# A change to a kernel

A Trainium2 kernel in Tile. Each change is traced through the code before it is run; then its result is given, and at the end why.

## The inputs

From the reference program:

~~~python
D_MODEL = 1024
BATCH = 1
SEQ = 256
DEPTH = 2
N_MIXERS = 2
N_HEADS = 8
HEAD_DIM = D_MODEL // N_HEADS
ATTN_WIDTH = N_HEADS * HEAD_DIM
BLOCK = 256
TOPK_BLOCKS = 3
QUERY_CHUNK = 32
CONV_WIDTH = 3
D_FF = int(math.ceil((8 * D_MODEL / 3) / 256) * 256)
N_ATTN_LAYERS = (DEPTH + 1) // 2
N_CONV_LAYERS = DEPTH // 2
EPS = 1e-6
kernel_name = "hybrid_moba_shortconv_adaln"
_drawn_inputs = setup_inputs
def setup_inputs(seed: int = 0) -> dict:
    key = jax.random.key(seed)
    ks = jax.random.split(key, 16)
    f32 = jnp.float32
    nrm = lambda k, shape, s: (jax.random.normal(k, shape, f32) * s)
    return {
        "x": nrm(ks[0], (BATCH, SEQ, D_MODEL), 1.0),
        "c": nrm(ks[1], (BATCH, D_MODEL), 1.0),
        "w_ada": nrm(ks[2], (DEPTH, D_MODEL, 6 * D_MODEL), 0.5 * D_MODEL ** -0.5),
        "b_ada": nrm(ks[3], (DEPTH, 6 * D_MODEL), 0.02),
        "norm_mix": 1.0 + nrm(ks[4], (DEPTH, D_MODEL), 0.02),
        "norm_ffn": 1.0 + nrm(ks[5], (DEPTH, D_MODEL), 0.02),
        "w_qkv": nrm(ks[6], (N_ATTN_LAYERS, D_MODEL, 3 * ATTN_WIDTH), D_MODEL ** -0.5),
        "w_o": nrm(ks[7], (N_ATTN_LAYERS, ATTN_WIDTH, D_MODEL), ATTN_WIDTH ** -0.5),
        "q_gain": 1.0 + nrm(ks[8], (N_ATTN_LAYERS, HEAD_DIM), 0.02),
        "k_gain": 1.0 + nrm(ks[9], (N_ATTN_LAYERS, HEAD_DIM), 0.02),
        "w_in": nrm(ks[10], (N_CONV_LAYERS, D_MODEL, 3 * D_MODEL), D_MODEL ** -0.5),
        "conv_w": nrm(ks[11], (N_CONV_LAYERS, CONV_WIDTH, D_MODEL), CONV_WIDTH ** -0.5),
        "w_out": nrm(ks[12], (N_CONV_LAYERS, D_MODEL, D_MODEL), D_MODEL ** -0.5),
        "w_gate_up": nrm(ks[13], (DEPTH, D_MODEL, 2 * D_FF), D_MODEL ** -0.5),
        "w_down": nrm(ks[14], (DEPTH, D_FF, D_MODEL), D_FF ** -0.5),
    }
def setup_inputs(seed=0):
    import zlib
    import numpy as np
    out = dict(_drawn_inputs(seed))
    spreads = {}
    factors = {'norm_mix': 4.619, 'norm_ffn': 6.491, 'q_gain': 8.0, 'k_gain': 8.0}
    for name, (base, spread) in spreads.items():
        noise = np.random.default_rng([zlib.crc32(name.encode()), seed]).standard_normal(out[name].shape)
        drawn = base * np.exp(spread * noise) if base else spread * noise
        out[name] = __import__('jax').numpy.asarray(drawn.astype(out[name].dtype))
    for name, factor in factors.items():
        out[name] = (out[name] * factor).astype(out[name].dtype)
    return out
~~~

## The kernel

This version passes the check below.

~~~python
from contextlib import ExitStack
import concourse.bass as bass
import concourse.tile as tile
from concourse import mybir
from concourse._compat import with_exitstack
from concourse.masks import make_identity
F32 = mybir.dt.float32
F32R = mybir.dt.float32r
BF16 = mybir.dt.bfloat16
AF = mybir.ActivationFunctionType
ALU = mybir.AluOpType
AX = mybir.AxisListType
P = 128
S = 256
D = 1024
KD = D // P
H = 8
HD = 128
DEPTH = 2
D_FF = 2816
KF = D_FF // P
CW = 256
EPS = 1e-6
MASKED = -1e30
SH_M, SC_M, G_M, SH_F, SC_F, G_F = range(6)
@with_exitstack
def trunk_kernel(ctx: ExitStack, tc: tile.TileContext, x, c, w_ada, b_ada, norm_mix, norm_ffn, w_qkv, w_o,
                 q_gain, k_gain, w_in, conv_w, w_out, w_gate_up, w_down, out):
    nc = tc.nc
    const = ctx.enter_context(tc.tile_pool(name="const", bufs=1))
    wpool = ctx.enter_context(tc.tile_pool(name="wpool", bufs=1))
    act = ctx.enter_context(tc.tile_pool(name="act", bufs=1))
    tmp = ctx.enter_context(tc.tile_pool(name="tmp", bufs=2))
    psum = ctx.enter_context(tc.tile_pool(name="psum", bufs=1, space=bass.MemoryType.PSUM))
    def ps_gemm(name):
        return psum.tile([P, 2, CW], F32, tag="gemm", name=name, bufs=4)
    def ps_misc(name):
        return psum.tile([P, 512], F32, tag="misc", name=name, bufs=2)
    def ps_alt2(name):
        return psum.tile([P, 2, CW], F32, tag="alt", name=name, bufs=2)
    def ps_alt(name):
        return psum.tile([P, 512], F32, tag="alt", name=name, bufs=2)
    crow = const.tile([KD, P], F32, name="crow")
    nc.sync.dma_start(crow, c[0].rearrange("(j p) -> j p", p=P))
    ident = const.tile([P, P], F32, name="ident")
    make_identity(nc, ident)
    one = const.tile([P, 1], F32, name="one")
    nc.vector.memset(one, 1.0)
    one_b = const.tile([P, 1], BF16, name="one_b")
    nc.vector.memset(one_b, 1.0)
    inv_d = const.tile([P, 1], F32, name="inv_d")
    nc.vector.memset(inv_d, 1.0 / D)
    eps = const.tile([P, 1], F32, name="eps")
    nc.vector.memset(eps, EPS)
    causal = const.tile([P, P], F32, name="causal")
    nc.gpsimd.memset(causal, 0.0)
    nc.gpsimd.affine_select(out=causal, in_=causal, pattern=[[-1, P]], compare_op=ALU.is_ge, fill=MASKED, base=0,
                            channel_multiplier=1)
    mask_r = const.tile([P, P], F32R, name="mask_r")
    ident_r = const.tile([P, P], F32R, name="ident_r")
    def columns(dst, rows, n):
        ps = ps_misc("cols_ps")
        nc.tensor.transpose(ps[:, :n], rows[:n], ident[:n, :n])
        nc.vector.tensor_copy(dst, ps[:, :n])
    c_ps = ps_misc("c_ps")
    nc.tensor.transpose(c_ps[:, :KD], crow, ident[:KD, :KD])
    sc = const.tile([P, KD], F32, name="sc")
    nc.scalar.activation(sc, c_ps[:, :KD], AF.Silu)
    def load(src, nk, ncol, name):
        wf = wpool.tile([P, 8, CW], F32, tag="wf", name=name, bufs=5)
        flat = wf.rearrange("p k c -> p (k c)")[:, :nk * ncol].rearrange("p (k c) -> p k c", c=ncol)
        nc.sync.dma_start(flat, src.rearrange("(k p) c -> p k c", p=P))
        return flat
    def prep(src, nk, name):
        wf = load(src, nk, CW, "wf_" + name)
        wh = wpool.tile([P, 8, CW], F32R, tag="wh", name="wh_" + name, bufs=3)
        wl = wpool.tile([P, 8, CW], F32R, tag="wl", name="wl_" + name, bufs=3)
        split_w(wf, wh, wl, nk)
        return wh, wl
    def split_w(wf, wh, wl, nk):
        half = nk // 2
        for a, b in ((0, half), (half, nk)):
            nc.scalar.activation(wh[:, a:b], wf[:, a:b], AF.Copy)
            nc.vector.tensor_sub(wl[:, a:b], wf[:, a:b], wh[:, a:b].bitcast(F32))
    mod = const.tile([P, DEPTH * 48], F32, name="mod")
    acc_of = {}
    late, gets = [], [0]
    def ada_piece(l, part, i):
        w = load(w_ada[l, i * 256:(i + 1) * 256, part * D:(part + 1) * D], 2, D, f"wa_{l}_{part}_{i}")
        if i == 0:
            acc_of[l, part] = tmp.tile([P, D], F32, tag="acc", name=f"acc_{l}_{part}", bufs=1)
        acc = acc_of[l, part]
        for kk in range(2):
            k = 2 * i + kk
            if k == 0:
                nc.vector.tensor_scalar(acc, w[:, kk], sc[:, k:k + 1], None, op0=ALU.mult)
            else:
                nc.vector.scalar_tensor_tensor(acc, w[:, kk], sc[:, k:k + 1], acc, op0=ALU.mult, op1=ALU.add)
        if i == 3:
            parts = [tmp.tile([P, D], BF16, tag=f"part{n}", name=f"part{n}_{l}_{part}", bufs=1) for n in range(3)]
            for n, p in enumerate(parts):
                if n < 2:
                    nc.scalar.activation(p, acc, AF.Copy)
                    nc.vector.tensor_sub(acc if n == 0 else parts[2], acc, p)
            late.append((gets[0], l, part, parts))
    def ada_end(l, part, parts):
        ps = ps_misc(f"mod_ps_{l}_{part}")
        for j in range(KD):
            for n, p in enumerate(parts):
                nc.tensor.matmul(ps[:, j:j + 1], p[:, j * P:(j + 1) * P], one_b, start=n == 0, stop=n == 2)
        col = l * 48 + part * KD
        nc.vector.tensor_add(mod[:, col:col + KD], ps[:, :KD], b_cols[:, col:col + KD])
        if part in (SC_M, SC_F):
            g = v_cols[:, (0 if part == SC_M else 16) + l * KD:][:, :KD]
            nc.vector.scalar_tensor_tensor(mod[:, col:col + KD], mod[:, col:col + KD], 1.0, g,
                                           op0=ALU.add, op1=ALU.mult)
    def ada_ends(age=0):
        while late and gets[0] - late[0][0] >= age:
            ada_end(*late.pop(0)[1:])
    def mcol(l, part, k):
        i = l * 48 + part * KD + k
        return mod[:, i:i + 1]
    def ada_block(part, b):
        return load(w_ada[0, :, part * D + b * CW:][:, :CW], KD, CW, f"wa0_{part}_{b}")
    first = ada_block(SC_M, 0)
    brow = const.tile([DEPTH * 48, P], F32, name="brow")
    nc.sync.dma_start(brow, b_ada.rearrange("l (j p) -> (l j) p", p=P))
    vrow = const.tile([58, P], F32, name="vrow")
    nc.sync.dma_start(vrow[0:16], norm_mix.rearrange("l (j p) -> (l j) p", p=P))
    nc.sync.dma_start(vrow[16:32], norm_ffn.rearrange("l (j p) -> (l j) p", p=P))
    nc.sync.dma_start(vrow[32:56], conv_w[0].rearrange("w (j p) -> (w j) p", p=P))
    nc.sync.dma_start(vrow[56:57], q_gain)
    nc.sync.dma_start(vrow[57:58], k_gain)
    x_flat = act.tile([P, KD * (S + 2)], F32, tag="zh", name="x_tok")
    x_tok = x_flat[:, :2 * D].rearrange("p (t d) -> p t d", d=D)
    nc.sync.dma_start(x_tok, x[0].rearrange("(t p) d -> p t d", p=P))
    nc.vector.tensor_copy(mask_r, causal)
    nc.vector.tensor_copy(ident_r, ident)
    b_cols = const.tile([P, DEPTH * 48], F32, name="b_cols")
    v_cols = const.tile([P, 58], F32, name="v_cols")
    qg = const.tile([P, 1], F32, name="qg")
    kg = v_cols[:, 57:58]
    def conv_col(j, k):
        return v_cols[:, 32 + j * KD + k:][:, :1]
    chunks = []
    def add(key, src, nk=KD):
        chunks.append(("w", key, src, nk))
    def ada(l, part):
        return [("a", l, part, i) for i in range(4)]
    def mix(adas, ws, skip=0):
        done = 0
        for i, w in enumerate(ws):
            chunks.append(w)
            want = (len(adas) * max(i + 1 - skip, 0)) // (len(ws) - skip)
            chunks.extend(adas[done:want])
            done = want
    def w(key, src, nk=KD):
        return ("w", key, src, nk)
    qkv = []
    for n, t in ((1, "k"), (2, "v")):
        for j in range(4):
            qkv.append(w((t, j), w_qkv[0][:, n * D + j * CW:][:, :CW]))
    mix(ada(0, G_M) + ada(0, SC_F), qkv)
    mix(ada(0, SH_F), [w(("o", j), w_o[0][:, j * CW:][:, :CW]) for j in range(4)])
    def ffn_chunks(l):
        gu, dn = [], []
        for j in range(KF // 2):
            gu.append(w(("g", l, j), w_gate_up[l][:, j * CW:][:, :CW]))
            gu.append(w(("u", l, j), w_gate_up[l][:, D_FF + j * CW:][:, :CW]))
        for j in range(4):
            for i, (a, n) in enumerate(((0, 8), (8, 8), (16, 6))):
                dn.append(w(("d", l, j, i), w_down[l][a * P:(a + n) * P, j * CW:(j + 1) * CW], n))
        return gu, dn
    gu, dn = ffn_chunks(0)
    mix(ada(0, G_F) + ada(1, SH_M) + ada(1, SC_M), gu, 4)
    mix(ada(1, G_M) + ada(1, SC_F), dn)
    cin = []
    for j in range(4):
        for n, t in ((1, "cg"), (2, "cu"), (0, "cb")):
            cin.append(w((t, j), w_in[0][:, n * D + j * CW:][:, :CW]))
    mix(ada(1, SH_F), cin)
    mix([], [w(("co", j), w_out[0][:, j * CW:][:, :CW]) for j in range(4)])
    gu, dn = ffn_chunks(1)
    mix(ada(1, G_F), gu, 4)
    mix([], dn)
    ready = {}
    pos = [0]
    order = [i for i, ch in enumerate(chunks) if ch[0] == "w"]
    place = {chunks[i][1]: n for n, i in enumerate(order)}
    AHEAD = 2
    def produce(upto):
        while pos[0] < len(chunks) and pos[0] <= upto:
            ch = chunks[pos[0]]
            if ch[0] == "a":
                ada_piece(*ch[1:])
            else:
                ready[ch[1]] = prep(ch[2], ch[3], "_".join(map(str, ch[1])))
            pos[0] += 1
    def get(key):
        n = place[key]
        ada_ends(1)
        gets[0] += 1
        produce(order[min(n + AHEAD, len(order) - 1)])
        return ready.pop(key)
    def mm3(ps, lhs, rhs, first, last):
        (ah, al), (bh, bl) = lhs, rhs
        nc.tensor.matmul(ps, ah, bh, start=first, stop=False, skip_group_check=True)
        nc.tensor.matmul(ps, ah, bl, start=False, stop=False, skip_group_check=True)
        nc.tensor.matmul(ps, al, bh, start=False, stop=last, skip_group_check=True)
    def feat_gemm(parts, xs, nk):
        xh, xl = xs
        for k in range(nk):
            for ps, (wh, wl) in parts:
                for o in range(2):
                    cs = slice(o * P, (o + 1) * P)
                    mm3(ps[:, o], (wh[:, k, cs], wl[:, k, cs]), (xh[:, k], xl[:, k]),
                        k == 0 and o == 0, k == nk - 1)
    def tok_gemm(parts, xs, nk, between={}):
        xh, xl = xs
        for k in range(nk):
            for fn, *args in between.get(k, ()):
                fn(*args)
            for ps, (wh, wl) in parts:
                for t in range(2):
                    ts = slice(t * P, (t + 1) * P)
                    mm3(ps[:, t], (xh[:, k, ts], xl[:, k, ts]), (wh[:, k], wl[:, k]),
                        k == 0 and t == 0, k == nk - 1)
    def new_pair(tag, name, nk):
        return (act.tile([P, nk, S], F32R, tag=tag + "h", name=name + "h"),
                act.tile([P, nk, S], F32R, tag=tag + "l", name=name + "l"))
    RAW = KD * (S + 2)
    def wide_pair(name):
        flat = [act.tile([P, RAW], F32R, tag="z" + p, name=name + p) for p in "hl"]
        return (tuple(f[:, :KD * S].rearrange("p (k s) -> p k s", s=S) for f in flat),
                tuple(f.rearrange("p (k s) -> p k s", s=S + 2) for f in flat))
    def raw_in(pair):
        flat = [t.rearrange("p k s -> p (k s)") for t in pair]
        return tuple(f[:, KF * S - RAW:].rearrange("p (k s) -> p k s", s=S + 2) for f in flat)
    xT = act.tile([P, KD, S], F32, name="xT")
    def rstd_rows(r, name):
        ps = ps_misc(name)
        for t in range(2):
            nc.tensor.transpose(ps[:, t * P:(t + 1) * P], r[:, t:t + 1].to_broadcast([P, P]), ident)
        return ps[:, :S]
    def modulated_tile(hs, l, sh, scl, rows, k, name):
        t = tmp.tile([P, S], F32, tag="t", name="t_" + name, bufs=3)
        nc.vector.scalar_tensor_tensor(t, xT[:, k], mcol(l, scl, k), rows, op0=ALU.mult, op1=ALU.mult)
        nc.scalar.activation(hs[0][:, k], t, AF.Identity, bias=mcol(l, sh, k))
        nc.vector.scalar_tensor_tensor(hs[1][:, k], t, mcol(l, sh, k), hs[0][:, k].bitcast(F32),
                                       op0=ALU.add, op1=ALU.subtract)
    def modulated(l, sh, scl, rows, name):
        hs = new_pair("h", name, KD)
        for k in range(KD):
            modulated_tile(hs, l, sh, scl, rows, k, f"{name}_{k}")
        return hs
    class Norm:
        def __init__(self, name, l, sh, scl, raw):
            self.name, self.n, self.l, self.sh, self.scl, self.raw = name, 0, l, sh, scl, raw
        def take(self, k):
            sq = tmp.tile([P, S], F32, tag="sq", name=f"sq_{self.name}_{k}", bufs=2)
            nc.scalar.activation(sq, xT[:, k], AF.Square)
            if self.n == 0:
                self.sum = sq
            elif self.n == 1:
                s = tmp.tile([P, S], F32, tag="ssum", name=f"ss_{self.name}_{k}", bufs=1)
                nc.gpsimd.tensor_tensor(s, self.sum, sq, op=ALU.add)
                self.sum = s
            elif self.n < KD - 1:
                nc.gpsimd.tensor_tensor(self.sum, self.sum, sq, op=ALU.add)
            else:
                self.last = sq
            self.n += 1
            rh, rl = self.raw
            a = mcol(self.l, self.scl, k)
            nc.scalar.activation(rh[:, k, :S], xT[:, k], AF.Copy, scale=a)
            nc.vector.scalar_tensor_tensor(rl[:, k, :S], xT[:, k], a, rh[:, k, :S].bitcast(F32), op0=ALU.mult,
                                           op1=ALU.subtract)
            if k == 5:
                ada_ends()
                i = self.l * 48 + self.sh * KD
                sh = mod[:, i:i + KD].unsqueeze(2).to_broadcast([P, KD, 2])
                nc.scalar.activation(rh[:, :, S:], sh, AF.Copy)
                nc.vector.tensor_sub(rl[:, :, S:], sh, rh[:, :, S:].bitcast(F32))
        def rstd(self):
            ps = ps_misc("ms_" + self.name)
            for t in range(2):
                ts = slice(t * P, (t + 1) * P)
                nc.tensor.matmul(ps[:, t:t + 1], self.sum[:, ts], inv_d, start=True, stop=False)
                nc.tensor.matmul(ps[:, t:t + 1], self.last[:, ts], inv_d, start=False, stop=True)
            sd = tmp.tile([P, 2], F32, tag="sd", name="sd_" + self.name)
            r = tmp.tile([P, 2], F32, tag="rs", name="rs_" + self.name)
            with tc.high_priority(400):
                nc.scalar.activation(sd, ps[:, :2], AF.Sqrt, bias=eps)
                nc.vector.reciprocal(r, sd)
            self.r = r
        def rows(self):
            rows = tmp.tile([P, S], F32, tag="rrow", name="rrow_" + self.name, bufs=1)
            rr = rstd_rows(self.r, "rr_" + self.name)
            with tc.high_priority(400):
                nc.scalar.activation(rows, rr, AF.Copy)
            return rows
    def residual(ps, l, gate, k):
        nc.vector.scalar_tensor_tensor(xT[:, k], ps, mcol(l, gate, k), xT[:, k], op0=ALU.mult, op1=ALU.add)
    def out_proj(keys, xs, l, gate, done, between={}):
        groups = [[0, 1], [2], [3]] if len(keys[0]) == 1 else [[j] for j in range(4)]
        for js in groups:
            pss = {(j, o): psum.tile([P, S], F32, tag="gemm", name=f"op_{keys[j][0][0][0]}_{l}_{j}_{o}", bufs=4)
                   for j in js for o in range(2)}
            base = 0
            total = sum(nk for _, nk in keys[0])
            for i, (_, nk) in enumerate(keys[0]):
                ws = {j: get(keys[j][i][0]) for j in js}
                tiles = [(j, o, k) for j in js for o in range(2) for k in range(nk)]
                if js[0] == 0:
                    tiles.sort(key=lambda t: t[2])
                last = None
                for j, o, k in tiles:
                    if js[0] == 0 and k != last:
                        last = k
                        for fn, *args in between.get(k, ()):
                            fn(*args)
                    wh, wl = ws[j]
                    cs = slice(o * P, (o + 1) * P)
                    mm3(pss[j, o], (wh[:, k, cs], wl[:, k, cs]), (xs[0][:, base + k], xs[1][:, base + k]),
                        base + k == 0, base + k == total - 1)
                base += nk
            for (j, o), ps in pss.items():
                residual(ps, l, gate, 2 * j + o)
                done(2 * j + o)
    def split(dst, k, src, name, psum_src=False):
        nc.scalar.activation(dst[0][:, k], src, AF.Copy)
        nc.vector.tensor_sub(dst[1][:, k], src, dst[0][:, k].bitcast(F32))
    def raw_gemm(keys, norm, name):
        raw = norm.raw
        ada_ends()
        pss = [[psum.tile([P, S + 2], F32, tag="gemm", name=f"raw_{name}_{i}{o}", bufs=4) for o in range(2)]
               for i in range(2)]
        ws = [get(k) for k in keys]
        for k in range(KD):
            if k == 2:
                norm.rstd()
            if k == 4:
                rows = norm.rows()
                with tc.high_priority(400):
                    hs = modulated(norm.l, norm.sh, norm.scl, rows, name)
            for ps, (wh, wl) in zip(pss, ws):
                for o in range(2):
                    cs = slice(o * P, (o + 1) * P)
                    mm3(ps[o], (wh[:, k, cs], wl[:, k, cs]), (raw[0][:, k], raw[1][:, k]), k == 0, k == KD - 1)
        res = []
        for i, tag in enumerate("sa"):
            y = tmp.tile([P, 2, S], F32, tag=tag, name=f"rawy_{name}_{i}")
            b = tmp.tile([P, 2], F32, tag="rawb", name=f"rawb_{name}_{i}")
            for o in range(2):
                nc.vector.tensor_copy(b[:, o:o + 1], pss[i][o][:, S:S + 1])
                nc.vector.tensor_mul(y[:, o], pss[i][o][:, :S], rows)
            res.append((y, b))
        return res[0], res[1], hs
    def ffn(l, norm, av, done):
        for j in range(KF // 2):
            if j == 0:
                (s, bs), (a, ba), hs = raw_gemm([("g", l, j), ("u", l, j)], norm, f"f{l}")
                for o in range(2):
                    nc.scalar.activation(s[:, o], s[:, o], AF.Silu, bias=bs[:, o:o + 1])
                    nc.vector.scalar_tensor_tensor(a[:, o], a[:, o], ba[:, o:o + 1], s[:, o], op0=ALU.add,
                                                   op1=ALU.mult)
            else:
                new = ps_alt2 if j == 1 else ps_gemm
                pg, pu = new(f"pg_{l}_{j}"), new(f"pu_{l}_{j}")
                feat_gemm([(pg, get(("g", l, j)))], hs, KD)
                feat_gemm([(pu, get(("u", l, j)))], hs, KD)
                s = tmp.tile([P, 2, S], F32, tag="s", name=f"s_{l}_{j}")
                nc.scalar.activation(s, pg, AF.Silu)
                a = tmp.tile([P, 2, S], F32, tag="a", name=f"a_{l}_{j}")
                nc.vector.tensor_mul(a, s, pu)
            split(av, slice(2 * j, 2 * j + 2), a, f"{l}_{j}")
        out_proj([[(("d", l, j, i), n) for i, n in enumerate((8, 8, 6))] for j in range(4)], av, l, G_F, done)
    def mod_block(ps, part, b):
        col = part * KD + 2 * b
        m = mod[:, col:col + 2]
        nc.vector.tensor_add(m, ps, b_cols[:, col:col + 2])
        if part == SC_M:
            nc.vector.scalar_tensor_tensor(m, m, 1.0, v_cols[:, 2 * b:2 * b + 2], op0=ALU.add, op1=ALU.mult)
    def shift_products(ps, w, ks):
        for k in ks:
            nc.tensor.matmul(ps[:, :CW], sc[:, k:k + 1].to_broadcast([P, P]), w[:, k], start=k == 0, stop=k == KD - 1)
    def from_rows(ps, part, b):
        cols = tmp.tile([P, 2], F32, tag="mx", name=f"cols_{part}_{b}")
        for o in range(2):
            diag = tmp.tile([P, P], F32, tag="sqh", name=f"diag_{part}_{b}_{o}")
            nc.vector.scalar_tensor_tensor(diag, ps[:, o * P:(o + 1) * P], 1.0, ident, op0=ALU.mult, op1=ALU.mult,
                                           accum_out=cols[:, o:o + 1])
        mod_block(cols, part, b)
    def x_features(b):
        ps = ps_alt(f"xT_ps_{b}")
        for kk in range(2):
            for t in range(2):
                nc.tensor.transpose(ps[:, kk * S + t * P:][:, :P], x_tok[:, t, (2 * b + kk) * P:][:, :P], ident)
        nc.scalar.activation(xT[:, 2 * b:2 * b + 2], ps.rearrange("p (k s) -> p k s", s=S), AF.Copy)
    def normed(b):
        ts = []
        for k in (2 * b, 2 * b + 1):
            t = tmp.tile([P, S], F32, tag="t", name=f"t_m0_{k}", bufs=3)
            nc.vector.scalar_tensor_tensor(t, xT[:, k], mcol(0, SC_M, k), rows0, op0=ALU.mult, op1=ALU.mult)
            ts.append(t)
        return ts
    def q_operands(b, ts, wf):
        wh = wpool.tile([P, 8, CW], F32R, tag="wh", name=f"wh_q_{b}", bufs=3)
        wl = wpool.tile([P, 8, CW], F32R, tag="wl", name=f"wl_q_{b}", bufs=3)
        wv = wf.rearrange("p k (j c) -> p (k j) c", c=CW)
        nc.scalar.activation(wh[:, 0:4], wv[:, 0:4], AF.Copy)
        for k, t in zip((2 * b, 2 * b + 1), ts):
            nc.scalar.activation(hs[0][:, k], t, AF.Identity, bias=mcol(0, SH_M, k))
        nc.scalar.activation(wh[:, 4:8], wv[:, 4:8], AF.Copy)
        nc.vector.tensor_sub(wl[:, 0:4], wv[:, 0:4], wh[:, 0:4].bitcast(F32))
        for k, t in zip((2 * b, 2 * b + 1), ts):
            nc.vector.scalar_tensor_tensor(hs[1][:, k], t, mcol(0, SH_M, k), hs[0][:, k].bitcast(F32),
                                           op0=ALU.add, op1=ALU.subtract)
        nc.vector.tensor_sub(wl[:, 4:8], wv[:, 4:8], wh[:, 4:8].bitcast(F32))
        return wh, wl
    def q_products(k, ops, js):
        wh, wl = ops
        for j in js:
            for t in range(2):
                ts = slice(t * P, (t + 1) * P)
                i = 4 * (k % 2) + j
                mm3(pqs[j][:, t], (hs[0][:, k, ts], hs[1][:, k, ts]), (wh[:, i], wl[:, i]), k == 0 and t == 0,
                    k == KD - 1)
    hs = new_pair("h", "m0", KD)
    pqs = [ps_gemm(f"pq_{j}") for j in range(4)]
    with tc.manual_schedule(engines={mybir.EngineType.PE, mybir.EngineType.DVE, mybir.EngineType.Activation}):
        ps = ps_misc("mod_ps_sc0")
        shift_products(ps, first, range(KD))
        columns(b_cols, brow, DEPTH * 48)
        columns(v_cols, vrow, 58)
        nc.vector.tensor_scalar(qg, v_cols[:, 56:57], HD ** -0.5, None, op0=ALU.mult)
        from_rows(ps, SC_M, 0)
        ssq = const.tile([P, 2], F32, name="ssq0")
        for t in range(2):
            sq = tmp.tile([P, D], F32, tag="acc", name=f"sq0_{t}", bufs=1)
            nc.scalar.activation(sq, x_tok[:, t], AF.Square, accum_out=ssq[:, t:t + 1])
        std = const.tile([P, 2], F32, name="std0")
        nc.scalar.activation(std, ssq, AF.Sqrt, bias=eps, scale=1.0 / D)
        rstd0 = const.tile([P, 2], F32, name="rstd0")
        nc.vector.reciprocal(rstd0, std)
        x_features(0)
        w_sh = ada_block(SH_M, 0)
        wf = load(w_qkv[0][0:CW, 0:D], 2, D, "wf_q_0")
        ps = ps_alt("mod_ps_sh0")
        shift_products(ps, w_sh, range(4))
        rows0 = rstd_rows(rstd0, "rr_0")
        shift_products(ps, w_sh, range(4, KD))
        ts = normed(0)
        from_rows(ps, SH_M, 0)
        ops = q_operands(0, ts, wf)
        for b in range(4):
            if b < 3:
                w_sc, w_sh = ada_block(SC_M, b + 1), ada_block(SH_M, b + 1)
                wf = load(w_qkv[0][(b + 1) * CW:(b + 2) * CW, 0:D], 2, D, f"wf_q_{b + 1}")
                acc = tmp.tile([P, 2, P], F32, tag="t", name=f"acc_sc{b + 1}", bufs=3)
                for k in range(KD):
                    for o in range(2):
                        wo = w_sc[:, k, o * P:(o + 1) * P]
                        if k == 0:
                            nc.vector.tensor_scalar(acc[:, o], wo, sc[:, k:k + 1], None, op0=ALU.mult)
                        else:
                            nc.vector.scalar_tensor_tensor(acc[:, o], wo, sc[:, k:k + 1], acc[:, o], op0=ALU.mult,
                                                           op1=ALU.add)
            q_products(2 * b, ops, range(4))
            if b < 3:
                x_features(b + 1)
                q_products(2 * b + 1, ops, range(0))
                ps, ps_sc = ps_alt(f"mod_ps_sh{b + 1}"), ps_misc(f"mod_ps_sc{b + 1}")
                shift_products(ps, w_sh, range(6))
                for o in range(2):
                    nc.tensor.matmul(ps_sc[:, o:o + 1], acc[:, o], one, start=True, stop=True)
                shift_products(ps, w_sh, range(6, KD))
                q_products(2 * b + 1, ops, range(0, 4))
                mod_block(ps_sc[:, :2], SC_M, b + 1)
                ts = normed(b + 1)
                from_rows(ps, SH_M, b + 1)
                ops = q_operands(b + 1, ts, wf)
            else:
                q_products(2 * b + 1, ops, range(4))
    qT = act.tile([P, 2, H, S], F32, tag="ah", name="qkT")
    vp = act.tile([P, 2 * D + H * 3 * P], F32, tag="al", name="vp")
    v_sb = vp[:, :2 * D].rearrange("p (t d) -> p t d", d=D)
    probs = vp[:, 2 * D:].rearrange("p (h s) -> p h s", s=3 * P)
    rq = const.tile([P, 4, 2, 2], F32, name="rq")
    def tok_rstd(dst, src, name):
        ss = tmp.tile([P, 4], F32, tag="ss", name="ss_" + name)
        for t in range(2):
            for h in range(2):
                sq = tmp.tile([P, HD], F32, tag="sqh", name=f"sqh_{name}_{t}{h}")
                nc.scalar.activation(sq, src[:, t, h * HD:(h + 1) * HD], AF.Square,
                                     accum_out=ss[:, 2 * t + h:2 * t + h + 1])
        sd = tmp.tile([P, 4], F32, tag="sd4", name="sd_" + name)
        nc.scalar.activation(sd, ss, AF.Sqrt, bias=eps, scale=1.0 / HD)
        nc.vector.reciprocal(dst, sd)
    turned, prob = {}, {}
    def to_features(n, j, src):
        name = f"{n}_{j}"
        tk = tmp.tile([P, 2, CW], F32, tag="s", name="tk_" + name)
        if n == 0:
            tok_rstd(rq[:, j].rearrange("p t h -> p (t h)"), src, name)
            nc.scalar.activation(tk, src, AF.Copy)
        else:
            rk = tmp.tile([P, 4], F32, tag="rk", name="rk_" + name)
            tok_rstd(rk, src, name)
            for t in range(2):
                for h in range(2):
                    cs = slice(h * HD, (h + 1) * HD)
                    nc.scalar.activation(tk[:, t, cs], src[:, t, cs], AF.Copy, scale=rk[:, 2 * t + h:2 * t + h + 1])
        turned[n, j] = tk
    def turn(n, j):
        tk = turned.pop((n, j))
        pt = ps_misc(f"pt_{n}_{j}")
        for h in range(2):
            for t in range(2):
                nc.tensor.transpose(pt[:, h * S + t * P:][:, :P], tk[:, t, h * HD:(h + 1) * HD], ident)
        nc.scalar.activation(qT[:, n, 2 * j:2 * j + 2], pt.rearrange("p (h s) -> p h s", s=S), AF.Copy,
                             scale=kg if n else qg)
    def softmax(h):
        q, k = qT[:, 0, h], qT[:, 1, h]
        ps = ps_alt(f"s_{h}")
        nc.tensor.matmul(ps[:, 0:P], q[:, 0:P], k[:, 0:P], start=True, stop=False, skip_group_check=True)
        nc.tensor.matmul(ps[:, P:3 * P], q[:, P:S], k, start=False, stop=False, skip_group_check=True)
        nc.tensor.matmul(ps[:, 0:P], ident_r, mask_r, start=False, stop=True, skip_group_check=True)
        nc.tensor.matmul(ps[:, 2 * P:3 * P], ident_r, mask_r, start=False, stop=True, skip_group_check=True)
        mx = tmp.tile([P, 2], F32, tag="mx", name=f"mx_{h}")
        nb = tmp.tile([P, 2], F32, tag="nb", name=f"nb_{h}")
        sums = tmp.tile([P, 2], F32, tag="sums", name=f"sums_{h}")
        rs = tmp.tile([P, 2], F32, tag="rsm", name=f"rsm_{h}")
        pr = tmp.tile([P, 3 * P], F32, tag="a", name=f"pr_{h}")
        spans = (slice(0, P), slice(P, 3 * P))
        for t, sp in enumerate(spans):
            nc.vector.reduce_max(mx[:, t:t + 1], ps[:, sp], axis=AX.X)
        r = rq[:, h // 2, :, h % 2]
        nc.vector.scalar_tensor_tensor(nb, mx, -1.0, r, op0=ALU.mult, op1=ALU.mult)
        for t, sp in enumerate(spans):
            nc.scalar.activation(pr[:, sp], ps[:, sp], AF.Exp, bias=nb[:, t:t + 1], scale=r[:, t:t + 1],
                                 accum_out=sums[:, t:t + 1])
        nc.vector.reciprocal(rs, sums)
        for t, sp in enumerate(spans):
            nc.vector.tensor_scalar(pr[:, sp], pr[:, sp], rs[:, t:t + 1], None, op0=ALU.mult)
        prob[h] = pr
    def turn_probs(h):
        pr = prob.pop(h)
        pt = ps_misc(f"prt_{h}")
        for i in range(3):
            nc.tensor.transpose(pt[:, i * P:(i + 1) * P], pr[:, i * P:(i + 1) * P], ident)
        nc.scalar.activation(probs[:, h], pt[:, :3 * P], AF.Copy)
    ov, _ = wide_pair("ov")
    def mix_values(h):
        po = ps_misc(f"po_{h}")
        cs = slice(h * HD, (h + 1) * HD)
        nc.tensor.matmul(po[:, :S], v_sb[:, 0, cs], probs[:, h, :S], start=True, stop=False)
        nc.tensor.matmul(po[:, P:S], v_sb[:, 1, cs], probs[:, h, S:], start=False, stop=True)
        split(ov, h, po[:, :S], f"o{h}")
    for j in range(4):
        to_features(0, j, pqs[j])
    plan = {}
    for n, (g, k) in enumerate([[0, 1], [0, 2], [0, 3], [0, 4]]):
        plan.setdefault((g, k), []).append((turn, 0, n))
    for n, (g, k) in enumerate([[1, 3], [2, 3], [3, 3], [4, 3]]):
        plan.setdefault((g, k), []).append((turn, 1, n))
    for n, (g, k) in enumerate([[4, 1], [4, 5], [5, 1], [5, 5], [6, 1], [6, 5], [7, 1], [7, 5]]):
        plan.setdefault((g, k), []).append((turn_probs, n))
    for n, (g, k) in enumerate([[3, 4], [3, 4], [4, 6], [4, 6], [5, 6], [5, 6], [6, 6], [6, 6]]):
        plan.setdefault((g, k), []).append((softmax, n))
    for n, (g, k) in enumerate([[5, 2], [5, 4], [6, 2], [6, 4], [7, 2], [7, 4], [8, 2], [8, 2]]):
        plan.setdefault((g, k), []).append((mix_values, n))
    def between(g):
        return {k: plan[g, k] for k in range(KD) if (g, k) in plan}
    for j in range(4):
        pk = ps_gemm(f"pk_{j}")
        tok_gemm([(pk, get(("k", j)))], hs, KD, between(j))
        to_features(1, j, pk)
    for j in range(4):
        pv = ps_gemm(f"pv_{j}")
        tok_gemm([(pv, get(("v", j)))], hs, KD, between(4 + j))
        nc.scalar.activation(v_sb[:, :, j * CW:(j + 1) * CW], pv, AF.Copy)
    av = new_pair("a", "a0", KF)
    n0 = Norm("n0", 0, SH_F, SC_F, raw_in(av))
    out_proj([[(("o", j), KD)] for j in range(4)], ov, 0, G_M, n0.take, between(8))
    zv, zraw = wide_pair("zv")
    n1 = Norm("n1", 1, SH_M, SC_M, zraw)
    ffn(0, n0, av, n1.take)
    ups = [act.tile([P, 2, S + 2], F32, tag=f"up{i}", name=f"up{i}") for i in range(2)]
    for u in ups:
        nc.vector.memset(u[:, :, 0:2], 0.0)
    for j in range(4):
        up = ups[j % 2]
        if j == 0:
            (cg, bc), (cu, bu), hs = raw_gemm([("cg", j), ("cu", j)], n1, "m1")
            for o in range(2):
                nc.scalar.activation(cg[:, o], cg[:, o], AF.Identity, bias=bc[:, o:o + 1])
                nc.vector.scalar_tensor_tensor(up[:, o, 2:], cu[:, o], bu[:, o:o + 1], cg[:, o], op0=ALU.add,
                                               op1=ALU.mult)
        else:
            pc, pu = ps_gemm(f"pc_{j}"), ps_gemm(f"pu_{j}")
            feat_gemm([(pc, get(("cg", j)))], hs, KD)
            feat_gemm([(pu, get(("cu", j)))], hs, KD)
            cg = tmp.tile([P, 2, S], F32, tag="s", name=f"cg_{j}")
            nc.scalar.activation(cg, pc, AF.Copy)
            with tc.high_priority(400):
                nc.vector.tensor_mul(up[:, :, 2:], cg, pu)
        pb = ps_alt2(f"pb_{j}")
        feat_gemm([(pb, get(("cb", j)))], hs, KD)
        y = tmp.tile([P, 2, S], F32, tag="a", name=f"y_{j}")
        with tc.high_priority(400):
            for o in range(2):
                k = 2 * j + o
                nc.scalar.activation(y[:, o], up[:, o, 0:S], AF.Copy, scale=conv_col(0, k))
            for i in (1, 2):
                for o in range(2):
                    nc.vector.scalar_tensor_tensor(y[:, o], up[:, o, i:i + S], conv_col(i, 2 * j + o), y[:, o],
                                                   op0=ALU.mult, op1=ALU.add)
        z = tmp.tile([P, 2, S], F32, tag="s", name=f"z_{j}")
        with tc.high_priority(400):
            nc.vector.tensor_mul(z, y, pb)
            split(zv, slice(2 * j, 2 * j + 2), z, f"z{j}")
    av = new_pair("a", "a1", KF)
    n2 = Norm("n2", 1, SH_F, SC_F, raw_in(av))
    out_proj([[(("co", j), KD)] for j in range(4)], zv, 1, G_M, n2.take)
    of = out[0].rearrange("(t p) d -> p t d", p=P)
    o_sb = {}
    def store(k):
        ps = ps_misc(f"out_ps_{k}")
        for t in range(2):
            nc.tensor.transpose(ps[:, t * P:(t + 1) * P], xT[:, k, t * P:(t + 1) * P], ident)
        j, o = divmod(k, 2)
        if o == 0:
            o_sb[j] = tmp.tile([P, 2, 2 * P], F32, tag="s", name=f"osb_{j}")
        nc.scalar.activation(o_sb[j][:, :, o * P:(o + 1) * P], ps[:, :S].rearrange("p (t f) -> p t f", t=2), AF.Copy)
        if j == 3:
            nc.sync.dma_start(of[:, :, k * P:(k + 1) * P], o_sb[j][:, :, o * P:(o + 1) * P])
        elif o == 1:
            nc.sync.dma_start(of[:, :, j * 2 * P:(j + 1) * 2 * P], o_sb[j])
    ffn(1, n2, av, store)
_INS = ["x", "c", "w_ada", "b_ada", "norm_mix", "norm_ffn", "w_qkv", "w_o", "q_gain", "k_gain", "w_in", "conv_w",
        "w_out", "w_gate_up", "w_down"]
_OUTS = [((1, S, D), "float32")]
def kernel(**inputs):
    import numpy as _np
    import concourse.bacc as _bacc
    import concourse.tile as _tile
    from concourse import mybir as _mybir
    from concourse.bass_utils import run_bass_kernel_spmd as _run
    nc = _bacc.Bacc("TRN2", target_bir_lowering=False, num_devices=1)
    arrays, args = {}, []
    for name in _INS:
        a = _np.ascontiguousarray(inputs[name])
        arrays[f"in_{name}_dram"] = a
        args.append(nc.dram_tensor(f"in_{name}_dram", a.shape, _mybir.dt.from_np(a.dtype), kind="ExternalInput").ap())
    for i, (shape, dtype) in enumerate(_OUTS):
        dt = _mybir.dt.from_np(_np.dtype(dtype))
        args.append(nc.dram_tensor(f"out_{i}_dram", shape, dt, kind="ExternalOutput").ap())
    with _tile.TileContext(nc) as tc:
        trunk_kernel(tc, *args)
    r = _run(nc, [arrays], core_ids=[0])
    return r.results[0]["out_0_dram"]
~~~

## The check

Each version is built for the chip and then run in the instruction-level simulator with its race detector on. The run must end, and the outputs must be finite and agree with the reference within bounds. A version can fail by a data race, a semaphore race, a deadlock, NaN or inf, wrong values, a read of memory that it has not written, or a refusal by the build. The simulator fills memory that was never written with NaN and refuses most reads of bytes that still belong to an earlier tile. Tile gives a tile its slot at its first write; tiles of one tag take their slots in the order in which the code first writes them, while other ready work may be reordered; a deadlock over slots is found when the kernel is built.

## Change 1, to the kernel above

~~~diff
--- before.py
+++ after.py
@@ -122,7 +122,12 @@
         return mod[:, i:i + 1]
     def ada_block(part, b):
         return load(w_ada[0, :, part * D + b * CW:][:, :CW], KD, CW, f"wa0_{part}_{b}")
-    first = ada_block(SC_M, 0)
+    def ada_half(part, o):
+        return load(w_ada[0, :, part * D + o * P:][:, :P], KD, P, f"wa0_{part}_0{o}")
+    x_flat = act.tile([P, KD * (S + 2)], F32, tag="zh", name="x_tok")
+    x_tok = x_flat[:, :2 * D].rearrange("p (t d) -> p t d", d=D)
+    nc.sync.dma_start(x_tok, x[0].rearrange("(t p) d -> p t d", p=P))
+    first = {SC_M: [ada_half(SC_M, 0)]}
     brow = const.tile([DEPTH * 48, P], F32, name="brow")
     nc.sync.dma_start(brow, b_ada.rearrange("l (j p) -> (l j) p", p=P))
     vrow = const.tile([58, P], F32, name="vrow")
@@ -131,9 +136,6 @@
     nc.sync.dma_start(vrow[32:56], conv_w[0].rearrange("w (j p) -> (w j) p", p=P))
     nc.sync.dma_start(vrow[56:57], q_gain)
     nc.sync.dma_start(vrow[57:58], k_gain)
-    x_flat = act.tile([P, KD * (S + 2)], F32, tag="zh", name="x_tok")
-    x_tok = x_flat[:, :2 * D].rearrange("p (t d) -> p t d", d=D)
-    nc.sync.dma_start(x_tok, x[0].rearrange("(t p) d -> p t d", p=P))
     nc.vector.tensor_copy(mask_r, causal)
     nc.vector.tensor_copy(ident_r, ident)
     b_cols = const.tile([P, DEPTH * 48], F32, name="b_cols")
@@ -158,10 +160,13 @@
         return ("w", key, src, nk)
     qkv = []
     for n, t in ((1, "k"), (2, "v")):
-        for j in range(4):
+        for j in range(2 if t == "k" else 0, 4):
             qkv.append(w((t, j), w_qkv[0][:, n * D + j * CW:][:, :CW]))
-    mix(ada(0, G_M) + ada(0, SC_F), qkv)
-    mix(ada(0, SH_F), [w(("o", j), w_o[0][:, j * CW:][:, :CW]) for j in range(4)])
+    qkv += [w(("o", j), w_o[0][:, j * CW:][:, :CW]) for j in range(4)]
+    adas = ada(0, G_M) + ada(0, SC_F) + ada(0, SH_F)
+    for i, ch in enumerate(qkv):
+        chunks.append(ch)
+        chunks.extend(a for a, at in zip(adas, (0, 1, 2, 2, 3, 4, 5, 6, 7, 7, 8, 9)) if at == i)
     def ffn_chunks(l):
         gu, dn = [], []
         for j in range(KF // 2):
@@ -375,66 +380,58 @@
                 nc.vector.tensor_mul(a, s, pu)
             split(av, slice(2 * j, 2 * j + 2), a, f"{l}_{j}")
         out_proj([[(("d", l, j, i), n) for i, n in enumerate((8, 8, 6))] for j in range(4)], av, l, G_F, done)
-    def mod_block(ps, part, b):
-        col = part * KD + 2 * b
-        m = mod[:, col:col + 2]
-        nc.vector.tensor_add(m, ps, b_cols[:, col:col + 2])
+    def mod_sums(w, n, name):
+        ps = ps_misc("mod_ps_" + name)
+        for k in range(KD):
+            g = 32 * (k % 4)
+            nc.tensor.matmul(ps[g:g + 32, :n], sc[:, k:k + 1].to_broadcast([P, 32]), w[:, k], start=k < 4, stop=k >= 4,
+                             skip_group_check=True, tile_position=(0, g))
+        y = tmp.tile([P, CW], F32, tag="t", name="mod_y_" + name, bufs=3)
+        nc.vector.tensor_copy(y[:, :n], ps[:, :n])
+        return y
+    def mod_columns(y, part, col, n, name):
+        ps = ps_misc("mod_c_" + name)
+        for o in range(n):
+            nc.tensor.matmul(ps[:, o:o + 1], y[:, o * P:(o + 1) * P], four, start=True, stop=True)
+        c = part * KD + col
+        m = mod[:, c:c + n]
+        nc.vector.tensor_add(m, ps[:, :n], b_cols[:, c:c + n])
         if part == SC_M:
-            nc.vector.scalar_tensor_tensor(m, m, 1.0, v_cols[:, 2 * b:2 * b + 2], op0=ALU.add, op1=ALU.mult)
-    def shift_products(ps, w, ks):
-        for k in ks:
-            nc.tensor.matmul(ps[:, :CW], sc[:, k:k + 1].to_broadcast([P, P]), w[:, k], start=k == 0, stop=k == KD - 1)
-    def from_rows(ps, part, b):
-        cols = tmp.tile([P, 2], F32, tag="mx", name=f"cols_{part}_{b}")
-        for o in range(2):
-            diag = tmp.tile([P, P], F32, tag="sqh", name=f"diag_{part}_{b}_{o}")
-            nc.vector.scalar_tensor_tensor(diag, ps[:, o * P:(o + 1) * P], 1.0, ident, op0=ALU.mult, op1=ALU.mult,
-                                           accum_out=cols[:, o:o + 1])
-        mod_block(cols, part, b)
+            nc.vector.scalar_tensor_tensor(m, m, 1.0, v_cols[:, col:col + n], op0=ALU.add, op1=ALU.mult)
     def x_features(b):
-        ps = ps_alt(f"xT_ps_{b}")
+        ps = ps_misc(f"xT_ps_{b}")
         for kk in range(2):
             for t in range(2):
                 nc.tensor.transpose(ps[:, kk * S + t * P:][:, :P], x_tok[:, t, (2 * b + kk) * P:][:, :P], ident)
         nc.scalar.activation(xT[:, 2 * b:2 * b + 2], ps.rearrange("p (k s) -> p k s", s=S), AF.Copy)
-    def normed(b):
-        ts = []
-        for k in (2 * b, 2 * b + 1):
-            t = tmp.tile([P, S], F32, tag="t", name=f"t_m0_{k}", bufs=3)
-            nc.vector.scalar_tensor_tensor(t, xT[:, k], mcol(0, SC_M, k), rows0, op0=ALU.mult, op1=ALU.mult)
-            ts.append(t)
-        return ts
-    def q_operands(b, ts, wf):
-        wh = wpool.tile([P, 8, CW], F32R, tag="wh", name=f"wh_q_{b}", bufs=3)
-        wl = wpool.tile([P, 8, CW], F32R, tag="wl", name=f"wl_q_{b}", bufs=3)
-        wv = wf.rearrange("p k (j c) -> p (k j) c", c=CW)
-        nc.scalar.activation(wh[:, 0:4], wv[:, 0:4], AF.Copy)
-        for k, t in zip((2 * b, 2 * b + 1), ts):
-            nc.scalar.activation(hs[0][:, k], t, AF.Identity, bias=mcol(0, SH_M, k))
-        nc.scalar.activation(wh[:, 4:8], wv[:, 4:8], AF.Copy)
-        nc.vector.tensor_sub(wl[:, 0:4], wv[:, 0:4], wh[:, 0:4].bitcast(F32))
-        for k, t in zip((2 * b, 2 * b + 1), ts):
-            nc.vector.scalar_tensor_tensor(hs[1][:, k], t, mcol(0, SH_M, k), hs[0][:, k].bitcast(F32),
-                                           op0=ALU.add, op1=ALU.subtract)
-        nc.vector.tensor_sub(wl[:, 4:8], wv[:, 4:8], wh[:, 4:8].bitcast(F32))
-        return wh, wl
-    def q_products(k, ops, js):
-        wh, wl = ops
+    def normed(k):
+        t = tmp.tile([P, S], F32, tag="t", name=f"t_m0_{k}", bufs=3)
+        nc.vector.scalar_tensor_tensor(t, xT[:, k], mcol(0, SC_M, k), rows0, op0=ALU.mult, op1=ALU.mult)
+        return t
+    def h_operand(k, t):
+        nc.scalar.activation(hs[0][:, k], t, AF.Identity, bias=mcol(0, SH_M, k))
+        nc.vector.scalar_tensor_tensor(hs[1][:, k], t, mcol(0, SH_M, k), hs[0][:, k].bitcast(F32),
+                                       op0=ALU.add, op1=ALU.subtract)
+    def w_tiles(name):
+        return (wpool.tile([P, 8, CW], F32R, tag="wh", name="wh_" + name, bufs=3),
+                wpool.tile([P, 8, CW], F32R, tag="wl", name="wl_" + name, bufs=3))
+    def w_part(wf, wh, wl, a, n):
+        wv = wf.rearrange("p k (j c) -> p (k j) c", c=CW)[:, :n]
+        nc.scalar.activation(wh[:, a:a + n], wv, AF.Copy)
+        nc.vector.tensor_sub(wl[:, a:a + n], wv, wh[:, a:a + n].bitcast(F32))
+    def first_products(k, ops, js):
         for j in js:
+            wh, wl = ops[j // 4]
+            i = 4 * (k % 2) + j if j < 4 else 2 * (k % 2) + j - 4
             for t in range(2):
                 ts = slice(t * P, (t + 1) * P)
-                i = 4 * (k % 2) + j
-                mm3(pqs[j][:, t], (hs[0][:, k, ts], hs[1][:, k, ts]), (wh[:, i], wl[:, i]), k == 0 and t == 0,
+                mm3(accs[j][:, t], (hs[0][:, k, ts], hs[1][:, k, ts]), (wh[:, i], wl[:, i]), k == 0 and t == 0,
                     k == KD - 1)
     hs = new_pair("h", "m0", KD)
-    pqs = [ps_gemm(f"pq_{j}") for j in range(4)]
+    accs = [ps_gemm(f"pq_{j}") for j in range(4)] + [ps_alt2(f"pk_{j}") for j in range(2)]
     with tc.manual_schedule(engines={mybir.EngineType.PE, mybir.EngineType.DVE, mybir.EngineType.Activation}):
-        ps = ps_misc("mod_ps_sc0")
-        shift_products(ps, first, range(KD))
-        columns(b_cols, brow, DEPTH * 48)
-        columns(v_cols, vrow, 58)
-        nc.vector.tensor_scalar(qg, v_cols[:, 56:57], HD ** -0.5, None, op0=ALU.mult)
-        from_rows(ps, SC_M, 0)
+        four = const.tile([P, 1], F32, name="four")
+        nc.vector.reduce_sum(four, ident.rearrange("p (a b) -> p b a", b=32)[:, 0], axis=AX.X)
         ssq = const.tile([P, 2], F32, name="ssq0")
         for t in range(2):
             sq = tmp.tile([P, D], F32, tag="acc", name=f"sq0_{t}", bufs=1)
@@ -444,44 +441,64 @@
         rstd0 = const.tile([P, 2], F32, name="rstd0")
         nc.vector.reciprocal(rstd0, std)
         x_features(0)
-        w_sh = ada_block(SH_M, 0)
-        wf = load(w_qkv[0][0:CW, 0:D], 2, D, "wf_q_0")
-        ps = ps_alt("mod_ps_sh0")
-        shift_products(ps, w_sh, range(4))
-        rows0 = rstd_rows(rstd0, "rr_0")
-        shift_products(ps, w_sh, range(4, KD))
-        ts = normed(0)
-        from_rows(ps, SH_M, 0)
-        ops = q_operands(0, ts, wf)
+        rr0 = rstd_rows(rstd0, "rr_0")
+        rows0 = tmp.tile([P, S], F32, tag="rrow", name="rows0", bufs=1)
+        nc.scalar.activation(rows0, rr0, AF.Copy)
+        columns(b_cols, brow, DEPTH * 48)
+        columns(v_cols, vrow, 58)
+        nc.vector.tensor_scalar(qg, v_cols[:, 56:57], HD ** -0.5, None, op0=ALU.mult)
+        ops = [w_tiles("q_0"), w_tiles("k_0")]
+        for o in range(2):
+            w_sc = first[SC_M][o] if o == 0 else ada_half(SC_M, o)
+            w_sh = ada_half(SH_M, o)
+            wf = load(w_qkv[0][o * P:(o + 1) * P, 0:D], 1, D, f"wf_q_0{o}")
+            y = mod_sums(w_sc, P, f"sc0{o}")
+            mod_columns(y, SC_M, o, 1, f"sc0{o}")
+            t = normed(o)
+            y = mod_sums(w_sh, P, f"sh0{o}")
+            mod_columns(y, SH_M, o, 1, f"sh0{o}")
+            w_part(wf[:, :, :D // 2], *ops[0], 4 * o, 2)
+            h_operand(o, t)
+            w_part(wf[:, :, D // 2:], *ops[0], 4 * o + 2, 2)
+            if o == 0:
+                first_products(0, ops, range(4))
+        wf = load(w_qkv[0][0:CW, D:D + D // 2], 2, D // 2, "wf_k_0")
+        w_part(wf, *ops[1], 0, 4)
         for b in range(4):
             if b < 3:
+                name = b + 1
                 w_sc, w_sh = ada_block(SC_M, b + 1), ada_block(SH_M, b + 1)
-                wf = load(w_qkv[0][(b + 1) * CW:(b + 2) * CW, 0:D], 2, D, f"wf_q_{b + 1}")
-                acc = tmp.tile([P, 2, P], F32, tag="t", name=f"acc_sc{b + 1}", bufs=3)
-                for k in range(KD):
-                    for o in range(2):
-                        wo = w_sc[:, k, o * P:(o + 1) * P]
-                        if k == 0:
-                            nc.vector.tensor_scalar(acc[:, o], wo, sc[:, k:k + 1], None, op0=ALU.mult)
-                        else:
-                            nc.vector.scalar_tensor_tensor(acc[:, o], wo, sc[:, k:k + 1], acc[:, o], op0=ALU.mult,
-                                                           op1=ALU.add)
-            q_products(2 * b, ops, range(4))
+                rs = slice((b + 1) * CW, (b + 2) * CW)
+                wf, wf_k = load(w_qkv[0][rs, 0:D], 2, D, f"wf_q_{b + 1}"), load(w_qkv[0][rs, D:D + D // 2], 2, D // 2, f"wf_k_{b + 1}")
+            if b > 0:
+                first_products(2 * b, ops, range(4))
+            else:
+                first_products(1, ops, range(4))
             if b < 3:
+                y = mod_sums(w_sc, CW, f"sc{name}")
                 x_features(b + 1)
-                q_products(2 * b + 1, ops, range(0))
-                ps, ps_sc = ps_alt(f"mod_ps_sh{b + 1}"), ps_misc(f"mod_ps_sc{b + 1}")
-                shift_products(ps, w_sh, range(6))
-                for o in range(2):
-                    nc.tensor.matmul(ps_sc[:, o:o + 1], acc[:, o], one, start=True, stop=True)
-                shift_products(ps, w_sh, range(6, KD))
-                q_products(2 * b + 1, ops, range(0, 4))
-                mod_block(ps_sc[:, :2], SC_M, b + 1)
-                ts = normed(b + 1)
-                from_rows(ps, SH_M, b + 1)
-                ops = q_operands(b + 1, ts, wf)
+            if b > 0:
+                first_products(2 * b + 1, ops, range(0, 2))
             else:
-                q_products(2 * b + 1, ops, range(4))
+                first_products(0, ops, range(4, 5))
+            if b < 3:
+                mod_columns(y, SC_M, 2 * b + 2, 2, f"sc{name}")
+                ts = [normed(k) for k in (2 * b + 2, 2 * b + 3)]
+            if b > 0:
+                first_products(2 * b + 1, ops, range(2, 4))
+            if b < 3:
+                y = mod_sums(w_sh, CW, f"sh{name}")
+            first_products(2 * b, ops, range(5 if b == 0 else 4, 6))
+            if b < 3:
+                mod_columns(y, SH_M, 2 * b + 2, 2, f"sh{name}")
+            first_products(2 * b + 1, ops, range(4, 6))
+            if b < 3:
+                ops = [w_tiles(f"q_{name}"), w_tiles(f"k_{name}")]
+                w_part(wf[:, 0:1], *ops[0], 0, 4)
+                for k, t in zip((2 * b + 2, 2 * b + 3), ts):
+                    h_operand(k, t)
+                w_part(wf[:, 1:2], *ops[0], 4, 4)
+                w_part(wf_k, *ops[1], 0, 4)
     qT = act.tile([P, 2, H, S], F32, tag="ah", name="qkT")
     vp = act.tile([P, 2 * D + H * 3 * P], F32, tag="al", name="vp")
     v_sb = vp[:, :2 * D].rearrange("p (t d) -> p t d", d=D)
@@ -558,31 +575,33 @@
         nc.tensor.matmul(po[:, P:S], v_sb[:, 1, cs], probs[:, h, S:], start=False, stop=True)
         split(ov, h, po[:, :S], f"o{h}")
     for j in range(4):
-        to_features(0, j, pqs[j])
+        to_features(0, j, accs[j])
+    for j in range(2):
+        to_features(1, j, accs[4 + j])
     plan = {}
     for n, (g, k) in enumerate([[0, 1], [0, 2], [0, 3], [0, 4]]):
         plan.setdefault((g, k), []).append((turn, 0, n))
-    for n, (g, k) in enumerate([[1, 3], [2, 3], [3, 3], [4, 3]]):
+    for n, (g, k) in enumerate([[0, 6], [1, 1], [1, 4], [2, 4]]):
         plan.setdefault((g, k), []).append((turn, 1, n))
-    for n, (g, k) in enumerate([[4, 1], [4, 5], [5, 1], [5, 5], [6, 1], [6, 5], [7, 1], [7, 5]]):
+    for n, (g, k) in enumerate([[3, 0], [3, 1], [3, 6], [3, 7], [4, 4], [4, 5], [5, 2], [5, 3]]):
         plan.setdefault((g, k), []).append((turn_probs, n))
-    for n, (g, k) in enumerate([[3, 4], [3, 4], [4, 6], [4, 6], [5, 6], [5, 6], [6, 6], [6, 6]]):
+    for n, (g, k) in enumerate([[2, 2], [2, 2], [3, 0], [3, 0], [3, 6], [3, 6], [4, 4], [4, 4]]):
         plan.setdefault((g, k), []).append((softmax, n))
-    for n, (g, k) in enumerate([[5, 2], [5, 4], [6, 2], [6, 4], [7, 2], [7, 4], [8, 2], [8, 2]]):
+    for n, (g, k) in enumerate([[3, 4], [3, 6], [4, 2], [4, 6], [5, 2], [5, 6], [6, 2], [6, 2]]):
         plan.setdefault((g, k), []).append((mix_values, n))
     def between(g):
         return {k: plan[g, k] for k in range(KD) if (g, k) in plan}
-    for j in range(4):
+    for j in range(2, 4):
         pk = ps_gemm(f"pk_{j}")
-        tok_gemm([(pk, get(("k", j)))], hs, KD, between(j))
+        tok_gemm([(pk, get(("k", j)))], hs, KD, between(j - 2))
         to_features(1, j, pk)
     for j in range(4):
         pv = ps_gemm(f"pv_{j}")
-        tok_gemm([(pv, get(("v", j)))], hs, KD, between(4 + j))
+        tok_gemm([(pv, get(("v", j)))], hs, KD, between(2 + j))
         nc.scalar.activation(v_sb[:, :, j * CW:(j + 1) * CW], pv, AF.Copy)
     av = new_pair("a", "a0", KF)
     n0 = Norm("n0", 0, SH_F, SC_F, raw_in(av))
-    out_proj([[(("o", j), KD)] for j in range(4)], ov, 0, G_M, n0.take, between(8))
+    out_proj([[(("o", j), KD)] for j in range(4)], ov, 0, G_M, n0.take, between(6))
     zv, zraw = wide_pair("zv")
     n1 = Norm("n1", 1, SH_M, SC_M, zraw)
     ffn(0, n0, av, n1.take)
~~~

### Trace

1. Hunks in order.
   - Hunks 1-2: `ada_half` is added, the `x_tok` load moves up (tag `zh`), and `first` becomes a dict holding one [P,8,128] half (tag `wf`).
   - Hunk 3: chunks `("k",0)` and `("k",1)` are dropped, and 12 ada pieces are placed by an index list.
   - Hunk 4: `mod_sums` and `mod_columns` (tags `misc`, `t`) replace `shift_products` and `from_rows`; `x_features` moves from `alt` to `misc`; `w_part` and `first_products` are new; `accs` holds four `gemm` and two `alt` banks.
   - Hunks 4-5: the manual block is rebuilt with `four`, with `rows0` in tag `rrow`, and with k weights beside q weights.
   - Hunk 6: the plan of turns, softmaxes and mixes is renumbered; k loops over 2..3.

2. Loads. `ada_half` passes nk=8, ncol=128, so the view is 1024 floats of a 2048-float slot and `w[:, k]` is [P,128]. The `wf_q_0o` loads are [P,1,1024]; `wf_k` is [P,2,512]. The `wf` sequence with 5 slots is: 1 sc00, 2 sh00, 3 q00, 4 sc01, 5 sh01, 6 q01, 7 k0, 8 sc1, 9 sh1, 10 q1, 11 k1, 12 sc2, and so on. Tile 6 needs tile 1, read by `mod_sums` at o=0; 8 needs 3, read by both `w_part` calls at o=0; 12 needs 7, read before the b loop; 15 needs 10, read at the end of b=0. Every last reader stands earlier in the code, so the fixed order closes no cycle.

3. `mod_sums`. For k=0..7, g = 0,32,64,96,0,32,64,96. The stationary is [128,32] and the moving operand [128,n], with output `ps[g:g+32, :n]` at column tile g. Does the start at k=1 clear k=0's partial? The Trainium skill's PSUM page makes a first matmul clear bits over the bank times only the quadrants written, so the four starts touch four disjoint quadrants and k=4..7 add to the right one. May different column tiles share a bank? That page allows it for column tiles and forbids it for row tiles; the row here is always 0. All 128 partitions of columns :n are written before `tensor_copy(y[:, :n], ps[:, :n])`. Start partition 96 is among the legal 0/32/64/96.

4. `four`. The view `"p (a b) -> p b a"` with b=32, taken at b=0, gives `ident[p, 32a]` for a=0..3. The X sum is 1 at p = 0,32,64,96 and 0 elsewhere. Each quadrant of `y` holds 32 equal rows, so `y.T @ four` takes one row per quadrant: exactly the sum over the eight k. `make_identity` writes `ident` earlier. `mod_columns` uses separate start/stop matmuls into columns 0 and 1; the second clears bits, not data, so column 0 survives. With n=1, `c = part*8 + o`; later `c = part*8 + 2b+2`, n=2. `v_cols[:, col:col+n]` is norm_mix of layer 0. `b_cols` and `v_cols` are written by `columns` before the o loop.

5. PSUM slots. 4 gemm + 2 misc + 2 alt = 8 banks. `accs` holds gemm and alt throughout the block; everything else there is misc. Each misc tile (xT_ps, rr_0, cols_ps, mod_ps, mod_c) is read by code placed before the second misc tile after it is written: for b=0, mod_ps_sc1 is copied at once, xT_ps_1 is read by ACT, then mod_c_sc1. No cycle.

6. Tag `t`, 3 slots. The o loop runs y, t, y, y, t, y; the b loop runs y, t, t, y. In a b trip, y_sh needs the slot of y_sc, which the `mod_columns` matmuls have finished reading; the two `ts` stay live until `h_operand` at the end of the trip, before the next y. This closes. `rows0` takes `rrow`, whose next user is `Norm.rows`, far later.

7. Tags `wh`/`wl`, 3 slots: q0, k0, q1, then k1 in q0's slot. q0's last reader is `first_products(1, ops, range(4))`, at the top of b=0. q2 takes k0's slot, last read in b=0's `range(4, 6)`. This closes; the first three prepared chunks take the slots of k2, q3 and k3, all read by then.

8. Indices. q: i = 4*(k%2)+j. At o, the two parts fill 4o..4o+1 and 4o+2..4o+3, matching j=0..3. k weights: i = 2*(k%2)+j-4, and the [P,2,512] view flattens to that order in 0..3; slices 4..7 of the k tiles are unwritten but never read. Coverage: q at k=0 in the o loop, k=1 in b=0; k columns at k=0 through `range(4, 5)` and `range(5, 6)`, k=1 through `range(4, 6)`; in b=1..3, 2b and 2b+1 each cover 0..5 once. For every accumulator k=0 with t=0 comes first, and k=7 last.

9. `wf[:, :, :D // 2]` then flattens (k j) with k=1 and row stride 1024 against 2*256. Can that merge? With k of size one the address set is a plain step of 256, so the result is well defined. Whether the view function insists on strides for a size-one axis is not printed; this stays a small build risk.

10. Ada pieces. Twelve pieces match twelve positions over ten weights. G_M completes when w3 is produced (get 1) and ends at get 3, well before `residual`. SC_F completes at get 5 (w7) and ends at get 7, `("o",1)`, inside the first group's `ws`, before `take(0)`. SH_F completes at get 8, which produces up to w10; `take(5)` in that group calls `ada_ends()` before reading the shift. `part` tiles have one buffer: SC_F's are read at get 7 and SH_F's written at get 8. This closes.

11. Plan. `between` gets 0,1 for pk_2, pk_3; 2..5 for v; 6 for the output projection; all entries fall there. turn(1,2) at (1,4) follows `to_features(1, 2)` after group 0; turn(1,3) at (2,4) follows group 1. softmax 0,1 at (2,2) need turn(1,0) at (0,6); 6,7 at (4,4) need (2,4). mix 2 at (4,2) needs pv_1 (group 3) and probs 2 at (3,6); mix 6,7 at (6,2) need pv_3 (group 5) and probs at (5,2) and (5,3); `ov` 6 and 7 are read at k=6,7 afterward.

12. Tag `a` has two slots: at (3,0), softmax 3 writes pr_3 while pr_1's reader `turn_probs(1)` stands at (3,1). A deadlock? pr_3's first write is on ACT, outside the manual block. The transposes of pr_1 depend on pr_1 and a misc slot, whose readers do not need pr_3, so they can go first. s_3 occupies alt until pr_3's Exp, but s_4 uses the other slot and s_5 comes later. No cycle. Likewise tag `s`: six tiles precede the turns in code, but turns follow in the same order, and pk_2 needs only pq_0's bank, freed by the first `to_features`.

13. Space, in bytes per partition, small tiles padded to 32: wpool 90112; act 90272 plus 32 padding; large tmp tags 26624; small tmp tags about 640; const about 4960 before. Sum about 212640; `four` adds 32, giving 212672 against about 208 KiB. It fits, narrowly, on growth of 32 bytes.

14. Weighing. No unwritten read, unordered access or slot cycle appears. The riskiest new access is the four-quadrant accumulation, closed by `tile_position=(0, g)` with `start=k < 4` and the quadrant-wise clear. What remains is builder refusal over the size-one merge, the column tiles or space. Forecast: it passes.

Verdict before the run: it passes the check (chance of passing: 80 in 100).

### Result

The version passed the check.

## Why change 1 passed

A near version read memory that it had not written, or went out of bounds:

~~~text
RuntimeError: Attempt to read data for sbuf tensor mod_96 (id: 16) accessed memory that's uninitialized
~~~

From that version to this one:

~~~diff
--- before.py
+++ after.py
@@ -167,5 +167,5 @@
     for i, ch in enumerate(qkv):
         chunks.append(ch)
-        chunks.extend(a for a, at in zip(adas, (0, 1, 2, 3, 4, 5, 6, 7, 7, 8, 8, 9)) if at == i)
+        chunks.extend(a for a, at in zip(adas, (0, 1, 2, 2, 3, 4, 5, 6, 7, 7, 8, 9)) if at == i)
     def ffn_chunks(l):
         gu, dn = [], []
~~~

A tight place is the modulation scale SC_F of layer 0. `n0.take` reads it as `mcol(self.l, self.scl, k)` as soon as the first `out_proj` group (`[0, 1]`) ends, and `take` itself calls `ada_ends()` only at `k == 5`. So `ada_end` for SC_F must run inside a `get` no later than `("o", 1)`.

The rule comes from the code: `get` calls `ada_ends(1)` before `gets[0] += 1`, and `get` number n (from 0) produces through weight n+2. Finished parts that a `get` ends therefore wait out one whole `get`.

In this version SC_F's pieces sit at 3, 4, 5, 6. The last is produced in get 5 and stamped 6. Get 6 sees age 0, and get 7, `("o", 1)`, sees age 1 and writes `mod`.

In the near version they sit at 4, 5, 6, 7. The last is produced in get 6 and stamped 7. Get 7 sees age 0, and only get 8, `("o", 2)`, would end it. That is after `take(0)` has read the columns, which fits the message about uninitialized `mod_96`. The message does not name the reader; `take(0)` is likely.

The two tuples differ by moving G_M's last piece and SC_F one weight earlier, and one SH_F piece from 8 to 7.

The trace in hindsight. The forecast was right. Step 10 decided it: "SC_F completes at get 5 (w7) and ends at get 7" recounts correctly, with gets numbered from 0, and it places the end before `take(0)`. Step 14 singled out the four-quadrant accumulation as riskiest, while the near run shows the tighter margin was the ada placement, one position. Step 9 left the size-one view merge to unseen builder behaviour, and step 13's sum of 212672 against about 208 KiB stood close to the limit. The pass settles both for the build, along with the slot cycles of step 12, which leaned on the scheduler reordering ready work. How the quadrant accumulation behaves on a chip is not run.

To carry over. When work is re-interleaved into a produce-ahead list whose results are finished by an aged queue, count for each result the `get` that produces its last piece, the `get` that ends it, and the first reader, since a shift of one position can move the end past the read.
